# A change to a kernel

A Trainium2 kernel in raw Bass. Each change is traced through the code before it is run; then its result is given, and at the end why.

## The inputs

From the reference program:

~~~python
D_MODEL = 1024
BATCH = 1
SEQ = 1024
DEPTH = 1
DEC_BATCH = 8
DEC_SEQ = 4
PAST_LEN = 512
PAGE_SIZE = 128
HEAD_DIM = 64
MIX_W = D_MODEL
RW_W = MIX_W // 2
ATT_W = MIX_W - RW_W
RW_HEADS = RW_W // HEAD_DIM
ATT_HEADS = ATT_W // HEAD_DIM
IDX_HEADS = 4
IDX_DIM = 64
MAX_TOPK = 256
Q_BLOCK = 128
W_LORA = 64
A_LORA = 64
G_LORA = 128
GN_EPS = 64e-5
LN_EPS = 1e-5
D_FF = 11 * D_MODEL // 4
CONV_W = 3
NUM_BUCKETS = 32
MAX_DISTANCE = 128
DEEPNORM_ALPHA = (2 * DEPTH) ** 0.25
DEEPNORM_BETA = (8 * DEPTH) ** -0.25
SHIFT_COLS = 3 * RW_W + W_LORA + A_LORA + G_LORA
ATT_COLS = 3 * ATT_W + IDX_HEADS * IDX_DIM + IDX_DIM + IDX_HEADS
IN_COLS = SHIFT_COLS + ATT_COLS
kernel_name = 'rwkv7_dsa_hybrid_step'
~~~

The reference program's inputs, by name, type and shape:

~~~text
x_prompt: float32 [1, 1024, 1024]
x_sample: float32 [8, 4, 1024]
cache_k: float32 [1, 40, 128, 8, 64]
cache_v: float32 [1, 40, 128, 8, 64]
cache_kidx: float32 [1, 40, 128, 64]
page_table: int32 [8, 4]
state_wkv: float32 [1, 8, 8, 64, 64]
state_shift: float32 [1, 8, 1, 1792]
state_conv: float32 [1, 8, 2, 2816]
rel_bias: float32 [32, 8]
w_in: float32 [1, 1024, 3652]
shift_mu: float32 [1, 1792]
rw_w0: float32 [1, 512]
rw_w_up: float32 [1, 64, 512]
rw_a0: float32 [1, 512]
rw_a_up: float32 [1, 64, 512]
rw_g_up: float32 [1, 128, 512]
rw_k_k: float32 [1, 512]
rw_k_a: float32 [1, 512]
rw_r_k: float32 [1, 8, 64]
rw_gn_g: float32 [1, 512]
rw_gn_b: float32 [1, 512]
w_out: float32 [1, 1024, 1024]
ln1_g: float32 [1, 1024]
ln1_b: float32 [1, 1024]
ffn_w_up: float32 [1, 1024, 5632]
ffn_conv_w: float32 [1, 3, 2816]
ffn_conv_b: float32 [1, 2816]
ffn_w_down: float32 [1, 2816, 1024]
ln2_g: float32 [1, 1024]
ln2_b: float32 [1, 1024]
~~~

## The kernel

This version passes the check below. Parts that the changes do not touch are left out, as marked.

~~~python
import math
from contextlib import ExitStack
import numpy as np
import concourse.bass as bass
from concourse import mybir
F32 = mybir.dt.float32
F16 = mybir.dt.float16
I32 = mybir.dt.int32
U32 = mybir.dt.uint32
ALU = mybir.AluOpType
ACT = mybir.ActivationFunctionType
AX = mybir.AxisListType
P = 128
DM = 1024
T = 1024
NB, NT = 8, 4
NS = NB * NT
TOK = T + NS
KT = DM // P
D = 64
H = 8
HP = H // 2
TQ = T // P
IH = 4
PAST = 512
# ... lines 26 to 29 left out
FF = 2816
FT = FF // P
# ... lines 32 to 36 left out
SLAB = 256
XS, WSC = 16.0, 256.0
UN = 1.0 / (XS * WSC)
# ... lines 40 to 45 left out
MX0 = XT0 + KT * TOK
WR0 = MX0 + KT * TOK
NRING, NSTAGE = 4, 2
SW = KT * SLAB
WS0 = WR0 + NRING * SW
CO0 = WS0 + NSTAGE * SW
G0 = CO0 + 1700
END = 53200
SL_QI, SL_KI, SL_V, SL_Q, SL_K, SL_RW, SL_OUT = 0, 1, 2, 4, 6, 8, 15
SL_UP = SL_OUT + 4
SL_DN = SL_UP + FT
DN_G = (8, 8, 6)
NSLAB = SL_DN + 4 * len(DN_G)
def off(j):
    return P * j * (j + 1) // 2
class Banks:
    def __init__(self):
        self.names, self.by, self.nth = {}, [], []
    def add(self, name, by):
        assert name not in self.names
        self.names[name] = len(self.by)
        self.nth.append(self.by.count(by) + 1)
        self.by.append(by)
    def number(self, name):
        return self.names[name]
# ... lines 71 to 106 left out
def plan_banks():
    b = Banks()
    b.last_of_slab = {}
    def cols(slab, halves=(0, 1), by=("act", "act")):
        for m in halves:
            for n in range(3):
                b.add(("col", slab, m, n), by[m])
        b.last_of_slab[slab] = len(b.by) - 1
    def token_rows(slab, by, first=1, ahead=None):
# ... lines 116 to 120 left out
        b.last_of_slab[slab] = len(b.by) - 1
# ... lines 122 to 125 left out
    for n, (j, k0) in enumerate(INDEX_BLOCKS):
# ... lines 127 to 141 left out
    for kind, u in att_order():
# ... lines 143 to 238 left out
def ln1_order():
    steps = []
    for t in range(TQ + 1 + 2):
# ... lines 242 to 245 left out
        if t >= 2:
            steps.append(("t1", t - 2))
        if t == TQ:
            steps += [("up", (0, 0)), ("up", (1, 0))]
        if t == TQ + 1:
# ... lines 251 to 256 stand in the diff
    token_rows(SL_OUT, "dve", OUT_EARLY)
    token_rows(SL_OUT + 1, "dve")
    for kind, t in ln1_order():
        if kind == "t1":
# ... lines 261 to 266 left out
        for w in (SL_OUT + 2, SL_OUT + 3):
            b.add(("part", w) if kind == "part" else ("row", w, t), "dve")
            b.last_of_slab[w] = len(b.by) - 1
    for f in range(FT):
# ... lines 271 to 278 stand in the diff
            for pair in (0, TQ, *range(1, TQ // 2)):
                b.add(("dn", n, pair), "dve")
# ... lines 281 to 313 left out
CONST_AT, N_CONST = {}, 0
# ... lines 315 to 322 left out
    before, upto = j < t, j <= t
# ... lines 324 to 331 left out
    same = j // NT == t // NT
# ... lines 333 to 338 left out
RCONST_AT, N_RCONST = {}, 0
# ... lines 340 to 342 left out
def step_kernel(nc, i, o):
    ctx = ExitStack()
    with ctx:
        arena = ctx.enter_context(nc.sbuf_tensor("arena", [P, END], F32))
        banks = [ctx.enter_context(nc.psum_tensor(f"bank{n}", [P, 512], F32)) for n in range(8)]
        def sem(name):
            return ctx.enter_context(nc.semaphore(name))
        def words(at, *shape):
            n = int(np.prod(shape))
            a = arena[:, at:at + n]
            if len(shape) == 2:
                return a.rearrange("p (a b) -> p a b", b=shape[1])
            if len(shape) == 3:
                return a.rearrange("p (a b c) -> p a b c", b=shape[1], c=shape[2])
            if len(shape) == 4:
                return a.rearrange("p (a b c d) -> p a b c d", b=shape[1], c=shape[2], d=shape[3])
            return a
        def halves(at, *shape):
            n = int(np.prod(shape))
            a = arena[:, at:at + n // 2].bitcast(F16)
            if len(shape) == 2:
                return a.rearrange("p (a b) -> p a b", b=shape[1])
            return a
        XH, XL = halves(XT0, KT, TOK), halves(XT0 + KT * TOK // 2, KT, TOK)
        half = KT // 2 * TOK
        MXH = [halves(MX0 + q * half, KT // 2, TOK) for q in range(2)]
        MXL = [halves(MX0 + q * half + half // 2, KT // 2, TOK) for q in range(2)]
# ... lines 370 to 378 stand in the diff
            cursor[0] += int(np.prod(shape))
            assert cursor[0] <= G0
            return words(at, *shape)
        CON = const(N_CONST)
        def con(name, *shape):
            at, n = CONST_AT[name]
# ... lines 385 to 390 left out
        PAR = const(N_PAR)
        MU, W0, A0, KKP, KAP, RKP, GNG, GNB = (
            PAR[:, a:a + n] for a, n in ((0, 14), (14, 4), (18, 4), (22, 4), (26, 4), (30, 4), (34, 4), (38, 4)))
        CW = PAR[:, 42:42 + 4 * FT].rearrange("p (a f) -> p a f", a=4)
        SSH = PAR[:, 130:130 + RWT * NB].rearrange("p (a b) -> p a b", b=NB)
        SCV = PAR[:, 242:242 + FT * NB * 2].rearrange("p (a b) -> p a b", b=NB * 2)
# ... lines 397 to 401 left out
        SMALL = const(64)
        BITC = const(1)
        OMMU, W0H, A0H, KAPH, OMKAH, GNEPS = const(RWT), const(4), const(4), const(4), const(4), const(1)
        QT = words(G0, HP, TOK)
        KTT = words(G0 + HP * TOK, HP, TOK)
# ... lines 407 to 428 left out
        QIB = words(G0 + HP * TOK + NB // 2 * PAST, NB // 2, 2 * NT * IH)
# ... lines 430 to 440 left out
        SKB = [words(WR0 + q * SW, PG, HP, P) for q in range(4)]
        SVB = [words(WR0 + q * SW, PG, H * D) for q in range(4)]
        SP = words(WS0, 2, LS)
# ... lines 444 to 452 left out
        slab_in = [sem(f"slab_in{s}") for s in range(NSTAGE)]
        slab_hi, slab_scaled, slab_lo = sem("slab_hi"), sem("slab_scaled"), sem("slab_lo")
        filled = sem("filled")
        freed = {"act": sem("freed_by_act"), "dve": sem("freed_by_dve")}
# ... lines 457 to 480 left out
        plan = plan_banks()
        def bank(name):
            return banks[plan.number(name) % 8]
        def open_bank(pe, name):
            n = plan.number(name)
            if n >= 8:
                pe.wait_ge(freed[plan.by[n - 8]], plan.nth[n - 8])
            return banks[n % 8]
        def wait_job(eng, name):
            eng.wait_ge(filled, plan.number(name) + 1)
            return bank(name)
        def emptied(eng, name):
            n = plan.number(name)
            eng.wait_ge(freed[plan.by[n]], plan.nth[n])
        outs = [0]
        def out_dma(eng, dst, src):
            outs[0] += 1
            return eng.dma_start(dst, src).then_inc(outs_done, 16)
# ... lines 499 to 638 left out
        KS, RS, THA, SG = (region(HT) for _ in range(4))
# ... lines 640 to 649 left out
        VS, BE, GA = (region(HT) for _ in range(3))
# ... lines 651 to 1249 left out
        def rw_vector(dve, link):
# ... lines 1251 to 1483 left out
            def zmxl(_):
                dve.wait_ge(zfo_ready, 1)
                dve.wait_ge(zfo_hi, 1)
                dve.scalar_tensor_tensor(MXL[0][:, :, T:TOK], ZFO, XS, MXH[0][:, :, T:TOK], ALU.mult, ALU.subtract).then_inc(z_done, 1)
# ... lines 1488 to 1495 left out
        def rw_gpsimd(pool, split):
# ... lines 1497 to 1504 left out
            def level_products(i, l):
                if l <= 3:
                    pool.wait_ge(filled, plan.number(("p", i, l, 1)) + 1)
# ... lines 1508 to 1512 left out
            def zwt(_):
                emptied(pool, ("ztl", 0))
                pool.wait_ge(filled, plan.number(("zload", 0, HP - 1)) + 1)
# ... lines 1516 to 1518 left out
            def step(kind, *at):
                if kind in steps:
                    steps[kind](*at)
            return step
        X1 = words(G0, TQ + 1, DM)
# ... lines 1524 to 1542 stand in the diff
        conv_ready, silu_ready, cn_ready = sem("conv_ready"), sem("silu_ready"), sem("cn_ready")
        hh_ready, hl_ready = sem("hh_ready"), sem("hl_ready")
        dn_slab_used = sem("dn_slab_used")
        def sampled_up(a, first, n):
# ... lines 1547 to 1553 stand in the diff
        def late_sync(sp, load_slab):
            emptied(sp, ("y", NI - 1))
            sp.dma_start(X1[:, X1E:TQ, :], i["x"][P * X1E:T].rearrange("(t p) n -> p t n", p=P)).then_inc(resid_in, 16)
            sp.dma_start(X1[0:NS, TQ, :], i["x"][T:TOK]).then_inc(resid_in, 16)
            load_slab(SL_OUT + 2)
            sp.dma_start(LN1P.rearrange("p a b -> p (a b)"), i["ln1"].broadcast_to([P, 2 * DM])).then_inc(ln1_in, 16)
            load_slab(SL_OUT + 3)
            sp.wait_ge(wkv_out, 16 * HP)
            for w in range(SL_UP, SL_UP + 4):
                load_slab(w)
            for t in range(TQ + 1):
# ... lines 1565 to 1580 stand in the diff
                tn = P if t < TQ else NS
                sp.wait_ge(ln_done, TQ + 1 + n + 1)
                out_dma(sp, o["y"][P * t:P * t + tn], (Y2[:, t, :] if t < TQ else Y2S[0:NS]))
        def late_tensor(pe, mm, rows, cols, sample_part, sample_sum, token_rows, out_halves):
# ... lines 1585 to 1590 left out
            for kind, t in ln1_order():
# ... lines 1592 to 1609 left out
                for q in range(2):
                    b = open_bank(pe, ("t1", t, q))
                    for k in range(4):
                        last = nc.tensor.transpose(b[:, P * k:P * k + tn], X1[0:tn, t, P * (4 * q + k):P * (4 * q + k) + P],
# ... lines 1614 to 1625 stand in the diff
                r = w % NRING
                two = n < 3
                name, odd = (("dn", n, t // 2), t % 2) if two else (("dn", n, t), 0)
# ... lines 1629 to 1635 stand in the diff
                    last.then_inc(dn_slab_used, 1)
                if g == last_g and (odd or not two):
                    last.then_inc(filled, 1)
            def down_part(n, g):
                w, f0, kn = SL_DN + len(DN_G) * n + g, sum(DN_G[:g]), DN_G[g]
# ... lines 1641 to 1647 stand in the diff
                        last = mm(b[s, 0:SLAB], a, x[:, k, :], i < 4, i >= 3 * FT - 4)
                if g == last_g:
                    last.then_inc(filled, 1)
            def down_sum(n):
                emptied(pe, ("dp", n))
                b = open_bank(pe, ("dn", n, TQ))
                mm(b[0:NS, 0:SLAB], SUM4, PARTD[:, n % 2, :], True, True).then_inc(filled, 1)
            for n in range(3):
# ... lines 1656 to 1662 stand in the diff
                        if g == last_g and t == 1:
                            down_sum(n)
            pe.wait_ge(slab_lo, NSLAB)
            for g in range(len(DN_G)):
                down_part(3, g)
            for t in DOWN_TILES:
                if t == TQ:
                    down_sum(3)
# ... lines 1671 to 1676 stand in the diff
            for kind, t in ln1_order():
                if kind == "part":
                    continue
                if kind == "up":
                    f, n = t
                    b = wait_job(act, ("col", SL_UP + f, 0, n))
                    act.activation(UPB[:, f % 2, 2 + CH3 * n:2 + CH3 * n + CH3], b[:, 0:CH3], ACT.Copy, scale=UN).then_inc(freed["act"], 1)
                    continue
                tn = P if t < TQ else NS
                if kind == "row":
                    act.wait_ge(ln_var, t + 1)
                    act.activation(LNS[0:tn, 16:17], LNS[0:tn, 15:16], ACT.Sqrt).then_inc(ln_std, 1)
                    continue
                for q in range(2):
                    b = wait_job(act, ("t1", t, q))
# ... lines 1692 to 1699 stand in the diff
                    act.wait_ge(cn_ready, f - 1)
                u = UPB[:, f % 2, :]
                for n in range(2 if f < UP_EARLY else 0, 3):
                    b = wait_job(act, ("col", w, 0, n))
                    if n < 2:
                        act.activation(u[:, 2 + CH3 * n:2 + CH3 * n + CH3], b[:, 0:CH3], ACT.Copy,
                                       scale=UN).then_inc(freed["act"], 1)
                    else:
# ... lines 1708 to 1722 stand in the diff
                tn = P if t < TQ else NS
                act.wait_ge(ln_var, TQ + 1 + n + 1)
                act.activation(LNS[0:tn, 16:17], LNS[0:tn, 15:16], ACT.Sqrt).then_inc(ln_std, 1)
        def layer_norm(dve, link, x, done, par):
# ... lines 1727 to 1730 left out
            dve.tensor_scalar(LNS[0:tn, 15:16], LNS[0:tn, 13:14], 1.0, LN_EPS / ALPHA ** 2, ALU.mult, ALU.add).then_inc(ln_var, 1)
# ... lines 1732 to 1734 left out
            dve.scalar_tensor_tensor(x, x, LNS[0:tn, 17:18], par[0:tn, 1, :], ALU.mult, ALU.add).then_inc(ln_done, 1)
        def late_vector(dve, link):
            dve.wait_ge(resid_in, 16)
            def residual(n, t):
# ... lines 1739 to 1741 left out
                dve.scalar_tensor_tensor(x, b[0:tn, 0:SLAB], UN / ALPHA, x, ALU.mult, ALU.add).then_inc(freed["dve"], 1)
            def part(n):
                b = wait_job(dve, ("part", SL_OUT + n))
                if n >= 2:
                    dve.wait_ge(filled, plan.number(("row", SL_OUT + n - 2, TQ)) + 1)
                dve.tensor_copy(PARTO[:, n % 2, :], b[:, 0:SLAB]).then_inc(freed["dve"], 1)
# ... lines 1748 to 1755 left out
            for kind, t in ln1_order():
# ... lines 1757 to 1769 left out
                for q in range(2):
                    b = wait_job(dve, ("t1", t, q))
                    dve.wait_ge(x1_hi, 2 * t + q + 1)
                    s = (slice(None), slice(4 * q, 4 * q + 4), slice(P * t, P * t + tn))
# ... lines 1774 to 1780 stand in the diff
                link(dve.tensor_copy(sampled_up(u, 0, 2), SCV[:, f, :].rearrange("p (b x) -> p b x", x=2)))
# ... lines 1782 to 1792 stand in the diff
                for n in range(3):
                    b = wait_job(dve, ("col", w, 1, n))
                    c0 = CH3 * n
                    cn = CH3 if n < 2 else T - 2 * CH3
                    ins = dve.scalar_tensor_tensor(HF[:, f % 2, c0:c0 + cn], b[:, 0:cn], UN, SIL[:, c0:c0 + cn], ALU.mult, ALU.mult)
                    if n == 2:
                        ins = dve.scalar_tensor_tensor(HF[:, f % 2, T:TOK].rearrange("p (b t) -> p b t", t=NT),
# ... lines 1800 to 1809 stand in the diff
                c = slice(SLAB * n, SLAB * n + SLAB)
                b = wait_job(dve, ("dp", n))
                if n >= 2:
                    dve.wait_ge(filled, plan.number(("dn", n - 2, TQ)) + 1)
                dve.tensor_copy(PARTD[:, n % 2, :], b[:, 0:SLAB]).then_inc(freed["dve"], 1)
                for i, t in enumerate((0, TQ, *range(1, TQ // 2)) if n < 3 else DOWN_TILES):
# ... lines 1816 to 1822 left out
                    dve.scalar_tensor_tensor(x, src, UN / ALPHA, x, ALU.mult, ALU.add).then_inc(freed["dve"], 1)
                    if n == 3:
                        emptied(dve, ("dn", n, t))
                        layer_norm(dve, link, Y2[:, t, :] if t < TQ else Y2S[0:NS], TQ + 1 + i, LN2P)
# ... lines 1827 to 1845 stand in the diff
            late_sync(sp, load_slab)
        def stages_tensor(pe, mm, rows, cols, sample_part, sample_sum, token_rows, qk, transposes, values):
            def out_halves(w, ks, ts):
                r = w % NRING
                if ks[0] == 4:
                    pe.wait_ge(heads_lo, len(UNITS))
                    pe.wait_ge(aos_lo, 1)
                    pe.wait_ge(slab_lo, w + 1)
                for t in ts:
                    tn = P if t < TQ else NS
                    b = open_bank(pe, ("row", w, t)) if ks[0] == 4 else bank(("row", w, t))
                    for k in ks:
                        hi, lo = MXH[k // 4][:, k % 4, P * t:P * t + tn], MXL[k // 4][:, k % 4, P * t:P * t + tn]
# ... lines 1859 to 1877 left out
        def stages_vector(dve, rw, link):
            for step in rw_order():
                rw(*step)
            dve.sem_inc(mx_ready, 1)
# ... lines 1882 to 1900 left out
        def _(sp):
            def load_slab(w):
                if w >= NSTAGE:
                    sp.wait_ge(slab_hi, w - NSTAGE + 1)
                    sp.wait_ge(slab_lo, w - NSTAGE + 1)
                sp.dma_start(STG[w % NSTAGE], i["slabs"][w]).then_inc(slab_in[w % NSTAGE], 16)
# ... lines 1907 to 1958 left out
        def _(pe):
            def mm(out, lhsT, rhs, start, stop):
                return nc.tensor.matmul(out, lhsT, rhs, start=start, stop=stop, skip_group_check=True)
# ... lines 1962 to 1965 left out
            def sbias(k):
                k0, kn = ((0, PAST), (PAST, NS))[k]
# ... lines 1968 to 1979 left out
            def cols(w, ms=(0, 1), ns=range(3)):
                pe.wait_ge(slab_lo, w + 1)
                r = w % NRING
                for m in ms:
                    for n in ns:
                        b = open_bank(pe, ("col", w, m, n))
                        last = three(b[:, 0:CH3], [(WH[r][:, k, P * m:P * m + P], WL[r][:, k, P * m:P * m + P],
                                                    XH[:, k, CH3 * n:CH3 * n + CH3], XL[:, k, CH3 * n:CH3 * n + CH3])
                                                   for k in range(KT)], CH3)
                        last.then_inc(filled, 1)
# ... lines 1990 to 2019 left out
            xh, xl = (lambda k: XH[:, k, :]), (lambda k: XL[:, k, :])
# ... lines 2021 to 2124 left out
            def link(ins):
                chain[0] += 1
                ins.then_inc(act_chain, 1)
                act.wait_ge(act_chain, chain[0])
# ... lines 2129 to 2132 left out
            def split(w):
                s, r = w % NSTAGE, w % NRING
                act.wait_ge(slab_in[s], 16 * (w // NSTAGE + 1))
                if w >= NRING:
                    slab_free(act, w - NRING)
                act.activation(WH[r].rearrange("p a b -> p (a b)"), STG[s], ACT.Copy, scale=WSC).then_inc(slab_hi, 1)
                act.activation(STG[s], STG[s], ACT.Copy, scale=WSC).then_inc(slab_scaled, 1)
            rw_n = [0]
            def cols(w, dst, ms=(0, 1)):
                for m in ms:
                    for n in range(3):
                        b = wait_job(act, ("col", w, m, n))
                        if dst is None:
                            k = rw_n[0]
                            if k >= 4:
                                act.wait_ge(rwst_out[k % 4], 16 * (k // 4))
                            d = RWST[:, k % 4, :]
                            rw_n[0] += 1
                        else:
                            d = dst(m)[:, CH3 * n:CH3 * n + CH3]
                        act.activation(d, b[:, 0:CH3], ACT.Copy, scale=UN).then_inc(freed["act"], 1)
# ... lines 2154 to 2245 left out
        def _(dve):
            chain = [0]
            def link(ins):
                chain[0] += 1
                ins.then_inc(dve_chain, 1)
                dve.wait_ge(dve_chain, chain[0])
# ... lines 2252 to 2278 left out
            for (j, k0, kn) in IJ:
                for h in range(IH):
# ... lines 2281 to 2285 left out
                    else:
                        ins = dve.scalar_tensor_tensor(d, src, wt, d, ALU.mult, ALU.add)
# ... lines 2288 to 2309 left out
            def select(tiles):
                n = len(tiles)
                col = lambda k: SMALL[:, n * k:n * k + n]
# ... lines 2313 to 2363 left out
            for kind, u in att_order():
# ... lines 2365 to 2368 left out
                if kind == "lg":
# ... lines 2370 to 2374 left out
                    for qq in range(ps[-1][2] + 1):
                        for h2 in range(2):
                            r = 2 * u + h2
                            b = wait_job(dve, ("lg", j, 2 * hp + h2, qq))
                            for n, (k0, kn, q, c) in enumerate(ps):
                                if q == qq:
                                    m = MB[:, u % 2, h2, 0:kn] if n == 0 else IX[:, off(j) + k0:off(j) + k0 + kn]
                                    ins = dve.tensor_tensor_reduce(
# ... lines 2383 to 2416 left out
            def split(w):
                s, r = w % NSTAGE, w % NRING
                pool.wait_ge(slab_scaled, w + 1)
                pool.tensor_tensor(WL[r].rearrange("p a b -> p (a b)"), STG[s],
                                   WH[r].rearrange("p a b -> p (a b)"), ALU.subtract).then_inc(slab_lo, 1)
# ... lines 2422 to 2451 left out
def lay_out(v):
# ... lines 2453 to 2455 left out
    slab = lambda m: m.reshape(-1, P, m.shape[1]).transpose(1, 0, 2)
    w_in, up, down = w["w_in"][0], w["ffn_w_up"][0], w["ffn_w_down"][0]
    q0 = SHIFT
    k0, v0 = q0 + H * D, q0 + 2 * H * D
    qi0 = q0 + 3 * H * D
    ki0 = qi0 + IH * D
    slabs = np.zeros((NSLAB, P, KT, SLAB), np.float32)
    slabs[SL_QI] = slab(w_in[:, qi0:ki0])
# ... lines 2464 to 2467 left out
    for n in range(2):
        for s, c0 in ((SL_V, v0), (SL_Q, q0), (SL_K, k0)):
            slabs[s + n] = slab(w_in[:, c0 + SLAB * n:c0 + SLAB * n + SLAB])
    for n in range(7):
        slabs[SL_RW + n] = slab(w_in[:, SLAB * n:SLAB * n + SLAB])
# ... lines 2473 to 2480 stand in the diff
            slabs[SL_DN + len(DN_G) * n + g, :, 0:kn] = slab(down[P * k:P * (k + kn), SLAB * n:SLAB * n + SLAB])
            k += kn
    par = [tiles(w["shift_mu"][0]), tiles(w["rw_w0"][0]), tiles(w["rw_a0"][0]), tiles(w["rw_k_k"][0]), tiles(w["rw_k_a"][0]),
           tiles(w["rw_r_k"][0].reshape(-1)), tiles(w["rw_gn_g"][0]), tiles(w["rw_gn_b"][0])]
# ... lines 2485 to 2509 left out
    last = got["prw"].reshape(SHIFT, TOK)
# ... lines 2511 to 2518 left out
    return tuple(np.ascontiguousarray(a) for a in out)
def kernel(**inputs):
# ... lines 2521 to 2524 left out
    ins = {name: nc.dram_tensor(name, a.shape, mybir.dt.from_np(a.dtype), kind="ExternalInput").ap()
# ... lines 2526 to 2530 left out
~~~

## The check

Each version is built for the chip and then run in the instruction-level simulator with its race detector on. The run must end, and the outputs must be finite and agree with the reference within bounds. A version can fail by a data race, a semaphore race, a deadlock, NaN or inf, wrong values, a read of memory that it has not written, or a refusal by the build. The simulator fills memory that was never written with NaN and refuses most reads of bytes that still belong to an earlier tile.

## Change 1, to the kernel above

~~~diff
--- before.py
+++ after.py
@@ -251,6 +251,15 @@
             steps += [("up", (0, 1)), ("up", (1, 1))]
     return steps
 UP_EARLY = 2
+UP_PLAIN = 3
+TH2, TC = TOK // 2, TOK // 4
+HKEEP, HSPILL = 5, 11
+DOWN_ORDER = (*range(HKEEP), *range(HKEEP + HSPILL, FT), *range(HKEEP, HKEEP + HSPILL))
+UP_PRODUCTS = (("a", "x11"), ("d", "t3"), ("c", "t1"), ("b", "t2"), ("a", "x21"), ("d", "t4"), ("c", "x22"))
+UP_GROUPS = ((0, 2), (2, 4), (4, 6), (6, 7))
+UP_BANKS = (("b", "dve"), ("a", "act"), ("d", "dve"), ("c", "dve"))
+def h_slot(f):
+    return f + 6 if f < HKEEP else (f - HKEEP) % 6
 OUT_EARLY = 5
 DOWN_TILES = (0, TQ, *range(1, TQ))
 def late_banks(b, cols, token_rows):
@@ -271,8 +280,13 @@
         if f < UP_EARLY:
             b.add(("col", SL_UP + f, 0, 2), "act")
             cols(SL_UP + f, (1,), by=("act", "dve"))
+        elif f < UP_PLAIN:
+            cols(SL_UP + f, by=("act", "dve"))
         else:
-            cols(SL_UP + f, by=("act", "dve"))
+            for name, by in UP_BANKS:
+                for n in range(2):
+                    b.add((name + "up", f, n), by)
+            b.last_of_slab[SL_UP + f] = len(b.by) - 1
     for n in range(4):
         b.add(("dp", n), "dve")
         if n < 3:
@@ -370,9 +384,19 @@
         WH = [halves(WR0 + s * SW, KT, SLAB) for s in range(NRING)]
         WL = [halves(WR0 + s * SW + SW // 2, KT, SLAB) for s in range(NRING)]
         STG = [words(WS0 + s * SW, KT * SLAB) for s in range(NSTAGE)]
-        HB = [MX0 + TOK * f if f < 8 else G0 + TOK * (f - 8) for f in range(FT)]
+        UP0 = G0 + TOK * HSPILL
+        HB = [G0 + TOK * h_slot(f) for f in range(FT)]
         HH = [halves(HB[f], TOK) for f in range(FT)]
         HL = [halves(HB[f] + TOK // 2, TOK) for f in range(FT)]
+        HDA = [HB[f] if not 0 <= f - HKEEP < HSPILL else MX0 + TOK * (f - HKEEP) if f - HKEEP < 8 else UP0 + TOK * (f - HKEEP - 8)
+              for f in DOWN_ORDER]
+        HDH = [halves(a, TOK) for a in HDA]
+        HDL = [halves(a + TOK // 2, TOK) for a in HDA]
+        UWH = [halves(WR0 + 2 * SW * r, 7 * 512) for r in range(2)]
+        UWL = [halves(WR0 + 2 * SW * r + 7 * 256, 7 * 512) for r in range(2)]
+        TH = [halves(MX0 + 4 * TH2 * q, 4, TH2) for q in range(4)]
+        THL = [halves(MX0 + 4 * TH2 * q + 2 * TH2, 4, TH2) for q in range(4)]
+        TF = [words(G0 + 4 * TH2 * q, 4, TH2) for q in range(3)]
         cursor = [CO0]
         def const(*shape):
             at = cursor[0]
@@ -1524,19 +1548,28 @@
         LN1P = words(G0 + (TQ + 1) * DM, 2, DM)
         PARTO = words(G0 + (TQ + 3) * DM, 2, SLAB)
         UPW = 2 + T + NB * (NT + 2)
-        UP0 = G0 + TOK * (FT - 8)
-        UPB = words(UP0, 2, UPW)
-        T1 = words(UP0 + 2 * UPW, UPW)
-        SIL = words(UP0 + 3 * UPW, UPW)
-        HF = words(UP0 + 4 * UPW, 2, TOK)
-        CN = words(UP0 + 4 * UPW + 2 * TOK, FT, 2 * (NB + 1))
-        LNS = words(UP0 + 4 * UPW + 2 * TOK + FT * 2 * (NB + 1), 24)
+        UQ1, UQ7, UQ5, UQ = (words(UP0 + TH2 * k, TH2) for k in range(4))
+        US = words(UP0 + 4 * TH2, 3 * 512)
+        UB0 = UP0 + 4 * TH2 + 3 * 512
+        UPB = words(UB0, 2, UPW)
+        T1 = words(UB0 + 2 * UPW, UPW)
+        SIL = words(UB0 + 3 * UPW, UPW)
+        HF = words(UB0 + 4 * UPW, 2, TOK)
+        CN = words(UB0 + 4 * UPW + 2 * TOK, FT, 2 * (NB + 1))
+        LNS = words(UB0 + 4 * UPW + 2 * TOK + FT * 2 * (NB + 1), 24)
         Y2 = words(XT0, TQ, DM)
-        Y2S = words(UP0, DM)
-        LN2P = words(UP0 + DM, 2, DM)
-        PARTD = words(UP0 + 3 * DM, 2, SLAB)
-        assert (TQ + 3) * DM + 2 * SLAB <= UP0 - G0 and 3 * DM + 2 * SLAB <= END - UP0
+        Y2S = words(UB0, DM)
+        LN2P = words(UB0 + DM, 2, DM)
+        PARTD = words(UB0 + 3 * DM, 2, SLAB)
+        assert (TQ + 3) * DM + 2 * SLAB <= UB0 - G0 and 3 * DM + 2 * SLAB <= 4 * UPW
+        assert UB0 + 4 * UPW + 2 * TOK + FT * 2 * (NB + 1) + 24 <= END and (HSPILL - 8) * TOK <= UB0 - UP0
         x1d = nc.dram_tensor("x1d", [TOK, DM], F32, kind="Internal").ap()
+        hd = nc.dram_tensor("hd", [HSPILL, P, TOK], F32, kind="Internal").ap()
+        h_out, tp_chain = sem("h_out"), sem("tp_chain")
+        h_in = [sem(f"h_in{q}") for q in range(3)]
+        tf_ready, t3f_ready, t_hi, t3_hi, t_lo, t3_lo = (sem(n) for n in ("tf_ready", "t3f_ready", "t_hi", "t3_hi", "t_lo", "t3_lo"))
+        part_filled, part_read, q_ready, c22_ready = (sem(n) for n in ("part_filled", "part_read", "q_ready", "c22_ready"))
+        sums_ready, uw_hi, uw_lo, h_ready = (sem(n) for n in ("sums_ready", "uw_hi", "uw_lo", "h_ready"))
         resid_in, ln1_in, ln2_in = sem("resid_in"), sem("ln1_in"), sem("ln2_in")
         ln_var, ln_std, ln_done = sem("ln_var"), sem("ln_std"), sem("ln_done")
         x1_out, x1_hi = sem("x1_out"), sem("x1_hi")
@@ -1547,7 +1580,9 @@
             return a[:, T + 2:UPW].rearrange("p (b x) -> p b x", x=NT + 2)[:, :, first:first + n]
         def slab_free(act, w):
             k, g = divmod(w - SL_DN, len(DN_G))
-            if w < SL_DN or g == len(DN_G) - 1:
+            if SL_DN - NRING <= w < SL_DN:
+                act.wait_ge(filled, plan.last_of_slab[SL_DN - (2 if w % NRING < 2 else 1)] + 1)
+            elif w < SL_DN or g == len(DN_G) - 1:
                 act.wait_ge(filled, plan.last_of_slab[w] + 1)
             else:
                 act.wait_ge(dn_slab_used, (len(DN_G) - 1) * k + g + 1)
@@ -1565,16 +1600,29 @@
                 tn = P if t < TQ else NS
                 sp.wait_ge(ln_done, t + 1)
                 sp.dma_start(x1d[P * t:P * t + tn], X1[0:tn, t, :]).then_inc(x1_out, 16)
-            for w in range(SL_UP + 4, SL_DN + NRING):
+            for w in range(SL_UP + 4, SL_DN + 3):
+                f = w - SL_UP - 5
+                if 0 <= f - HKEEP < HSPILL:
+                    sp.wait_ge(hl_ready, f + 1)
+                    sp.dma_start(hd[f - HKEEP], arena[:, HB[f]:HB[f] + TOK]).then_inc(h_out, 16)
                 load_slab(w)
-            sp.wait_ge(cn_ready, FT)
-            out_dma(sp, o["conv"], CN)
+            def reload(q, f0, fn, at):
+                sp.dma_start(words(at, fn, TOK), hd[f0:f0 + fn].rearrange("f p n -> p f n")).then_inc(h_in[q], 16)
             sp.wait_ge(filled, plan.last_of_slab[SL_DN - 1] + 1)
+            sp.wait_ge(h_out, 16 * HSPILL)
+            reload(0, 0, 5, MX0)
+            load_slab(SL_DN + 3)
+            reload(1, 5, 3, MX0 + 5 * TOK)
+            sp.wait_ge(hl_ready, FT)
+            reload(2, 8, HSPILL - 8, UP0)
             sp.wait_ge(x1_out, 16 * (TQ + 1))
-            sp.wait_ge(hl_ready, FT)
             sp.dma_start(Y2, x1d[0:T].rearrange("(t p) n -> p t n", p=P)).then_inc(resid_in, 16)
             sp.dma_start(Y2S[0:NS], x1d[T:TOK]).then_inc(resid_in, 16)
             sp.dma_start(LN2P.rearrange("p a b -> p (a b)"), i["ln2"].broadcast_to([P, 2 * DM])).then_inc(ln2_in, 16)
+            sp.wait_ge(cn_ready, FT)
+            out_dma(sp, o["conv"], CN)
+            for w in range(SL_DN + NRING, NSLAB):
+                load_slab(w)
             for w in range(SL_DN + NRING, NSLAB):
                 load_slab(w)
             for n, t in enumerate(DOWN_TILES):
@@ -1614,12 +1662,43 @@
                                                    IDN[0:tn, 0:tn])
                     last.then_inc(filled, 1)
             emptied(pe, ("t1", TQ, 1))
-            for f in range(FT):
+            for f in range(UP_PLAIN):
                 if f < UP_EARLY:
                     cols(SL_UP + f, (0,), (2,))
                     cols(SL_UP + f, (1,))
                 else:
                     cols(SL_UP + f)
+            moving = {"x11": (XH, XL, 0, 0), "x21": (XH, XL, 4, 0), "x22": (XH, XL, 4, TH2)}
+            for q in range(4):
+                moving[f"t{q + 1}"] = (TH[q], THL[q], 0, 0)
+            def up_products(f):
+                i = f - UP_PLAIN
+                wh, wl = UWH[f % 2], UWL[f % 2]
+                for c, (name, rhs) in enumerate(UP_PRODUCTS):
+                    xh, xl, k0, t0 = moving[rhs]
+                    if c in (0, 2, 4):
+                        pe.wait_ge(uw_lo, 3 * i + c // 2 + 1)
+                    if c == 6:
+                        pe.wait_ge(slab_lo, SL_UP + f + 1)
+                    if i == 0 and c == 1:
+                        pe.wait_ge(t3_lo, 1)
+                    if i == 0 and c in (2, 3, 5):
+                        pe.wait_ge(t_lo, (1, 2, None, 3)[c - 2])
+                    for n in range(2):
+                        if c < 4:
+                            b = open_bank(pe, (name + "up", f, n))
+                        else:
+                            b = bank((name + "up", f, n))
+                            pe.wait_ge(part_read, 6 * i + 2 * (c - 4) + n + 1)
+                        s = slice(t0 + TC * n, t0 + TC * n + TC)
+                        for k in range(4):
+                            w = slice(512 * c + P * k, 512 * c + P * k + P)
+                            mm(b[:, 0:TC], wh[:, w], xh[:, k0 + k, s], c < 4 and k == 0, False)
+                            mm(b[:, 0:TC], wh[:, w], xl[:, k0 + k, s], False, False)
+                            last = mm(b[:, 0:TC], wl[:, w], xh[:, k0 + k, s], False, k == 3)
+                        last.then_inc(part_filled if c < 3 else filled, 1)
+            for f in range(UP_PLAIN, FT):
+                up_products(f)
             last_g = len(DN_G) - 1
             def down(n, g, t):
                 w, f0, kn = SL_DN + len(DN_G) * n + g, sum(DN_G[:g]), DN_G[g]
@@ -1629,7 +1708,7 @@
                 b = open_bank(pe, name) if g == 0 and not odd else bank(name)
                 out = b[:, SLAB * odd:SLAB * odd + SLAB]
                 for k in range(kn):
-                    hi, lo = HH[f0 + k][:, P * t:P * t + P], HL[f0 + k][:, P * t:P * t + P]
+                    hi, lo = HDH[f0 + k][:, P * t:P * t + P], HDL[f0 + k][:, P * t:P * t + P]
                     for m, (a, x) in enumerate(((hi, WH[r]), (hi, WL[r]), (lo, WH[r]))):
                         last = mm(out, a, x[:, k, :], g == 0 and k == 0 and m == 0 and not odd, g == last_g and k == kn - 1 and m == 2)
                 if two and g < last_g and t == TQ - 1:
@@ -1641,7 +1720,7 @@
                 r = w % NRING
                 b = open_bank(pe, ("dp", n)) if g == 0 else bank(("dp", n))
                 for k in range(kn):
-                    hi, lo = HH[f0 + k][:, T:TOK], HL[f0 + k][:, T:TOK]
+                    hi, lo = HDH[f0 + k][:, T:TOK], HDL[f0 + k][:, T:TOK]
                     for m, (a, x) in enumerate(((hi, WH[r]), (hi, WL[r]), (lo, WH[r]))):
                         i = 3 * (f0 + k) + m
                         s = slice(NS * (i % 4), NS * (i % 4) + NS)
@@ -1656,7 +1735,11 @@
                 for g, kn in enumerate(DN_G):
                     pe.wait_ge(slab_lo, SL_DN + len(DN_G) * n + g + 1)
                     if n == 0:
-                        pe.wait_ge(hl_ready, sum(DN_G[:g]) + kn)
+                        mine = DOWN_ORDER[sum(DN_G[:g]):sum(DN_G[:g]) + kn]
+                        pe.wait_ge(hl_ready, max(mine) + 1)
+                        for q, f in enumerate((HKEEP, HKEEP + 5, HKEEP + 8)):
+                            if f in mine:
+                                pe.wait_ge(h_in[q], 16)
                     down_part(n, g)
                     for t in range(TQ):
                         down(n, g, t)
@@ -1671,6 +1754,9 @@
                     continue
                 for g in range(len(DN_G)):
                     down(3, g, t)
+        def up_source(f, g):
+            st = STG[(SL_UP + f) % NSTAGE]
+            return (st[:, 0:1024], US[:, 0:1024], st[:, 1024:2048], US[:, 1024:1536])[g]
         def late_scalar(act, link, split):
             for w in (SL_OUT + 2, SL_OUT + 3, SL_UP, SL_UP + 1):
                 split(w)
@@ -1692,8 +1778,33 @@
                     act.activation(XH[:, 4 * q:4 * q + 4, P * t:P * t + tn],
                                    b.rearrange("p (k t) -> p k t", k=4)[:, :, 0:tn], ACT.Copy, scale=XS).then_inc(x1_hi, 1)
             split(SL_UP + 2)
-            split(SL_UP + 3)
-            for f in range(FT):
+            def token_hi(q):
+                act.wait_ge(t3f_ready if q == 2 else tf_ready, 1 if q == 2 else (1, 2, None, 3)[q])
+                act.activation(TH[q], TF[(0, 1, 2, 0)[q]], ACT.Copy).then_inc(t3_hi if q == 2 else t_hi, 1)
+            def up_scale(f):
+                w = SL_UP + f
+                act.wait_ge(slab_in[w % NSTAGE], 16 * (w // NSTAGE + 1))
+                act.activation(STG[w % NSTAGE], STG[w % NSTAGE], ACT.Copy, scale=WSC).then_inc(slab_scaled, 1)
+            def up_hi(f):
+                act.wait_ge(sums_ready, f - UP_PLAIN + 1)
+                for g, (c0, c1) in enumerate(UP_GROUPS):
+                    if f < UP_PLAIN + 2:
+                        act.wait_ge(filled, plan.last_of_slab[SL_UP + 2 * (f - UP_PLAIN)] + 1)
+                    elif g == 0:
+                        act.wait_ge(part_filled, 6 * (f - UP_PLAIN - 2) + 4)
+                    else:
+                        act.wait_ge(filled, plan.number(("bdc"[g - 1] + "up", f - 2, 1)) + 1)
+                    ins = act.activation(UWH[f % 2][:, 512 * c0:512 * c1], up_source(f, g), ACT.Copy)
+                    ins.then_inc(uw_hi if g < 3 else slab_hi, 1)
+            def up_silu(f):
+                act.wait_ge(conv_ready, f + 1)
+                act.activation(SIL[:, 0:UPW - 2], T1[:, 0:UPW - 2], ACT.Silu).then_inc(silu_ready, 1)
+            def up_hh(f):
+                act.wait_ge(h_ready, f - UP_PLAIN + 1)
+                if f >= HKEEP + 6:
+                    act.wait_ge(h_out, 16 * (f - HKEEP - 5))
+                act.activation(HH[f], HF[:, f % 2, :], ACT.Copy, scale=XS).then_inc(hh_ready, 1)
+            for f in range(UP_PLAIN):
                 w = SL_UP + f
                 if f >= 2:
                     act.wait_ge(conv_ready, f - 1)
@@ -1708,15 +1819,56 @@
                         act.activation(u[:, 2 + 2 * CH3:2 + T], b[:, 0:T - 2 * CH3], ACT.Copy, scale=UN)
                         act.activation(sampled_up(u, 2, NT), b[:, T - 2 * CH3:CH3].rearrange("p (b t) -> p b t", t=NT),
                                        ACT.Copy, scale=UN).then_inc(freed["act"], 1)
+                if f == 0:
+                    token_hi(0)
+                    token_hi(1)
+                    token_hi(2)
+                if f == 2:
+                    token_hi(3)
                 if f:
                     emptied(act, ("col", w - 1, 1, 2))
-                act.wait_ge(conv_ready, f + 1)
-                act.activation(SIL[:, 0:UPW - 2], T1[:, 0:UPW - 2], ACT.Silu).then_inc(silu_ready, 1)
+                up_silu(f)
                 emptied(act, ("col", w, 1, 2))
-                if f == 8:
+                if f == 0:
                     act.wait_ge(x1_out, 16 * (TQ + 1))
                 act.activation(HH[f], HF[:, f % 2, :], ACT.Copy, scale=XS).then_inc(hh_ready, 1)
-                split(w + NRING)
+                if f == 0:
+                    up_scale(UP_PLAIN)
+                if f == 1:
+                    up_hi(UP_PLAIN)
+                    up_scale(UP_PLAIN + 1)
+                if f == 2:
+                    up_hi(UP_PLAIN + 1)
+            for f in range(UP_PLAIN, FT):
+                i = f - UP_PLAIN
+                if i:
+                    act.wait_ge(q_ready, 2 * i)
+                for k, (name, dst) in enumerate((("a", UQ1), ("d", UQ7), ("c", UQ5))):
+                    if i and k == 1:
+                        act.wait_ge(c22_ready, i)
+                    for n in range(2):
+                        act.wait_ge(part_filled, 6 * i + 2 * k + n + 1)
+                        act.activation(dst[:, TC * n:TC * n + TC], bank((name + "up", f, n))[:, 0:TC], ACT.Copy,
+                                       scale=UN).then_inc(part_read, 1)
+                if f + 2 < FT:
+                    up_scale(f + 2)
+                if i:
+                    up_silu(f - 1)
+                act.wait_ge(hl_ready, f - 1)
+                for n in range(2):
+                    b = wait_job(act, ("aup", f, n))
+                    act.activation(HF[:, f % 2, TC * n:TC * n + TC], b[:, 0:TC], ACT.Copy, scale=UN).then_inc(freed["act"], 1)
+                if i:
+                    up_hh(f - 1)
+                if f + 2 < FT:
+                    up_hi(f + 2)
+                elif f + 2 == FT:
+                    split(SL_DN)
+            split(SL_DN + 1)
+            up_silu(FT - 1)
+            up_hh(FT - 1)
+            for w in range(SL_DN + 2, SL_DN + NRING):
+                split(w)
             for w in range(SL_DN + NRING, NSLAB):
                 split(w)
             for n, t in enumerate(DOWN_TILES):
@@ -1774,7 +1926,44 @@
                     dve.scalar_tensor_tensor(XL[s], b.rearrange("p (k t) -> p k t", k=4)[:, :, 0:tn], XS, XH[s],
                                              ALU.mult, ALU.subtract).then_inc(freed["dve"], 1)
             link(dve.memset(UPB[:, :, 0:2], 0.0))
-            for f in range(FT):
+            def token_sum(q, terms):
+                ins = dve.scalar_tensor_tensor(TF[q], terms[0][0], 1.0, terms[0][1], ALU.mult, ALU.subtract)
+                for x, op in terms[1:]:
+                    link(ins)
+                    ins = dve.scalar_tensor_tensor(TF[q], TF[q], 1.0, x, ALU.mult, op)
+                ins.then_inc(tf_ready, 1)
+            def token_lo(q, buf, n):
+                dve.wait_ge(t_hi, n)
+                dve.scalar_tensor_tensor(THL[q], TF[buf], 1.0, TH[q], ALU.mult, ALU.subtract).then_inc(t_lo, 1)
+            def up_sums(f):
+                w, st = SL_UP + f, STG[(SL_UP + f) % NSTAGE]
+                a11, a21, a12, a22 = (st[:, 512 * q:512 * q + 512] for q in range(4))
+                s1, s2, s4 = (US[:, 512 * q:512 * q + 512] for q in range(3))
+                dve.wait_ge(slab_scaled, w + 1)
+                if f > UP_PLAIN:
+                    dve.wait_ge(slab_lo, w)
+                link(dve.scalar_tensor_tensor(s1, a21, 1.0, a22, ALU.mult, ALU.add))
+                link(dve.scalar_tensor_tensor(s2, s1, 1.0, a11, ALU.mult, ALU.subtract))
+                dve.scalar_tensor_tensor(s4, a12, 1.0, s2, ALU.mult, ALU.subtract)
+                link(dve.scalar_tensor_tensor(a21, a11, 1.0, a21, ALU.mult, ALU.subtract))
+                dve.sem_inc(sums_ready, 1)
+            def up_conv(f):
+                u = UPB[:, f % 2, :]
+                link(dve.tensor_scalar(T1[:, 0:UPW - 2], u[:, 0:UPW - 2], CW[:, 0, f:f + 1], CW[:, 3, f:f + 1], ALU.mult, ALU.add))
+                link(dve.scalar_tensor_tensor(T1[:, 0:UPW - 2], u[:, 1:UPW - 1], CW[:, 1, f:f + 1], T1[:, 0:UPW - 2],
+                                              ALU.mult, ALU.add))
+                dve.scalar_tensor_tensor(T1[:, 0:UPW - 2], u[:, 2:UPW], CW[:, 2, f:f + 1], T1[:, 0:UPW - 2],
+                                         ALU.mult, ALU.add).then_inc(conv_ready, 1)
+            def up_hl(f):
+                dve.wait_ge(hh_ready, f + 1)
+                dve.scalar_tensor_tensor(HL[f], HF[:, f % 2, :], XS, HH[f], ALU.mult, ALU.subtract).then_inc(hl_ready, 1)
+            dve.wait_ge(x1_out, 16 * (TQ + 1))
+            emptied(dve, ("t1", TQ, 1))
+            quarter = lambda a, k, t: a[:, 4 * k:4 * k + 4, TH2 * t:TH2 * t + TH2]
+            token_sum(0, ((quarter(XH, 0, 1), quarter(XH, 0, 0)), (quarter(XL, 0, 1), ALU.add), (quarter(XL, 0, 0), ALU.subtract)))
+            dve.wait_ge(tf_ready, 1)
+            token_sum(1, ((quarter(XH, 1, 1), TF[0]), (quarter(XL, 1, 1), ALU.add)))
+            for f in range(UP_PLAIN):
                 w, u = SL_UP + f, UPB[:, f % 2, :]
                 if f >= 2:
                     dve.wait_ge(cn_ready, f - 1)
@@ -1782,11 +1971,7 @@
                 emptied(dve, ("col", w, 0, 2))
                 if f:
                     dve.wait_ge(silu_ready, f)
-                link(dve.tensor_scalar(T1[:, 0:UPW - 2], u[:, 0:UPW - 2], CW[:, 0, f:f + 1], CW[:, 3, f:f + 1], ALU.mult, ALU.add))
-                link(dve.scalar_tensor_tensor(T1[:, 0:UPW - 2], u[:, 1:UPW - 1], CW[:, 1, f:f + 1], T1[:, 0:UPW - 2],
-                                              ALU.mult, ALU.add))
-                dve.scalar_tensor_tensor(T1[:, 0:UPW - 2], u[:, 2:UPW], CW[:, 2, f:f + 1], T1[:, 0:UPW - 2],
-                                         ALU.mult, ALU.add).then_inc(conv_ready, 1)
+                up_conv(f)
                 dve.wait_ge(silu_ready, f + 1)
                 if f >= 2:
                     dve.wait_ge(hh_ready, f - 1)
@@ -1800,10 +1985,64 @@
                                                        b[:, cn:CH3].rearrange("p (b t) -> p b t", t=NT), UN,
                                                        sampled_up_shifted(SIL), ALU.mult, ALU.mult)
                     ins.then_inc(freed["dve"], 1)
-                dve.wait_ge(hh_ready, f + 1)
-                if f == 8:
-                    dve.wait_ge(x1_out, 16 * (TQ + 1))
-                dve.scalar_tensor_tensor(HL[f], HF[:, f % 2, :], XS, HH[f], ALU.mult, ALU.subtract).then_inc(hl_ready, 1)
+                up_hl(f)
+                if f == 0:
+                    token_lo(0, 0, 1)
+                    up_sums(UP_PLAIN)
+                if f == 1:
+                    token_lo(1, 1, 2)
+                    dve.wait_ge(t_lo, 2)
+                    token_sum(0, ((quarter(XH, 1, 0), TF[1]), (quarter(XL, 1, 0), ALU.add)))
+                    token_lo(3, 0, 3)
+                    up_sums(UP_PLAIN + 1)
+            def up_h(f):
+                dve.wait_ge(silu_ready, f + 1)
+                emptied(dve, ("cup", f, 1))
+                emptied(dve, ("aup", f, 1))
+                h = HF[:, f % 2, :]
+                dve.scalar_tensor_tensor(h[:, 0:T], SIL[:, 0:T], 1.0, h[:, 0:T], ALU.mult, ALU.mult)
+                hs = h[:, T:TOK].rearrange("p (b t) -> p b t", t=NT)
+                dve.scalar_tensor_tensor(hs, sampled_up_shifted(SIL), 1.0, hs, ALU.mult, ALU.mult).then_inc(h_ready, 1)
+            for f in range(UP_PLAIN, FT):
+                i, u = f - UP_PLAIN, UPB[:, f % 2, :]
+                dve.wait_ge(cn_ready, f - 1)
+                dve.tensor_copy(sampled_up(u, 0, 2), SCV[:, f, :].rearrange("p (b x) -> p b x", x=2))
+                if i:
+                    emptied(dve, ("cup", f - 1, 1))
+                for n in range(2):
+                    s = slice(TC * n, TC * n + TC)
+                    b = wait_job(dve, ("bup", f, n))
+                    dve.wait_ge(part_read, 6 * i + n + 1)
+                    dve.scalar_tensor_tensor(UQ[:, s], b[:, 0:TC], UN, UQ1[:, s], ALU.mult, ALU.add).then_inc(freed["dve"], 1)
+                emptied(dve, ("bup", f, 1))
+                dve.sem_inc(q_ready, 2)
+                dve.wait_ge(part_read, 6 * i + 6)
+                link(dve.scalar_tensor_tensor(UQ5, UQ5, 1.0, UQ, ALU.mult, ALU.add))
+                pn = T - TH2
+                dve.scalar_tensor_tensor(u[:, 2 + TH2:2 + T], UQ5[:, 0:pn], 1.0, UQ7[:, 0:pn], ALU.mult, ALU.add)
+                by_entry = lambda a: a[:, pn:TH2].rearrange("p (b t) -> p b t", t=NT)
+                dve.scalar_tensor_tensor(sampled_up(u, 2, NT), by_entry(UQ5), 1.0, by_entry(UQ7), ALU.mult,
+                                         ALU.add).then_inc(c22_ready, 1)
+                if i:
+                    up_h(f - 1)
+                if f + 2 < FT:
+                    up_sums(f + 2)
+                for n in range(2):
+                    b = wait_job(dve, ("dup", f, n))
+                    dve.scalar_tensor_tensor(u[:, 2 + TC * n:2 + TC * n + TC], b[:, 0:TC], UN, UQ[:, TC * n:TC * n + TC],
+                                             ALU.mult, ALU.add).then_inc(freed["dve"], 1)
+                if i:
+                    up_hl(f - 1)
+                for n in range(2):
+                    b = wait_job(dve, ("cup", f, n))
+                    c0 = TH2 + TC * n
+                    dve.scalar_tensor_tensor(HF[:, f % 2, c0:c0 + TC], b[:, 0:TC], UN, UQ[:, TC * n:TC * n + TC],
+                                             ALU.mult, ALU.add).then_inc(freed["dve"], 1)
+                emptied(dve, ("dup", f, 1))
+                dve.wait_ge(c22_ready, i + 1)
+                up_conv(f)
+            up_h(FT - 1)
+            up_hl(FT - 1)
             dve.wait_ge(resid_in, 16 * 5)
             dve.wait_ge(ln2_in, 16)
             for n in range(4):
@@ -1827,19 +2066,47 @@
         def sampled_up_shifted(a):
             return a[:, T + 2:UPW].rearrange("p (b x) -> p b x", x=NT + 2)[:, :, 0:NT]
         def late_gpsimd(pool, split):
+            chain = [0]
+            def pool_link(ins):
+                chain[0] += 1
+                ins.then_inc(tp_chain, 1)
+                pool.wait_ge(tp_chain, chain[0])
             split(SL_OUT + 2)
             split(SL_OUT + 3)
             split(SL_UP)
             split(SL_UP + 1)
             split(SL_UP + 2)
-            split(SL_UP + 3)
+            pool.wait_ge(x1_out, 16 * (TQ + 1))
+            emptied(pool, ("t1", TQ, 1))
+            quarter = lambda a, k, t: a[:, 4 * k:4 * k + 4, TH2 * t:TH2 * t + TH2]
+            pool_link(pool.tensor_tensor(TF[2], quarter(XH, 1, 1), quarter(XH, 0, 1), ALU.subtract))
+            pool_link(pool.tensor_tensor(TF[2], TF[2], quarter(XL, 1, 1), ALU.add))
+            pool.tensor_tensor(TF[2], TF[2], quarter(XL, 0, 1), ALU.subtract).then_inc(t3f_ready, 1)
+            def up_lo(f):
+                for g, (c0, c1) in enumerate(UP_GROUPS):
+                    if g < 3:
+                        pool.wait_ge(uw_hi, 3 * (f - UP_PLAIN) + g + 1)
+                    else:
+                        pool.wait_ge(slab_hi, SL_UP + f + 1)
+                    s = slice(512 * c0, 512 * c1)
+                    pool.tensor_tensor(UWL[f % 2][:, s], up_source(f, g), UWH[f % 2][:, s],
+                                       ALU.subtract).then_inc(uw_lo if g < 3 else slab_lo, 1)
             for f in range(FT):
                 u = UPB[:, f % 2, :]
-                emptied(pool, ("col", SL_UP + f, 0, 2))
+                if f < UP_PLAIN:
+                    emptied(pool, ("col", SL_UP + f, 0, 2))
+                else:
+                    pool.wait_ge(c22_ready, f - UP_PLAIN + 1)
                 pool.tensor_copy(CN[:, f, 0:2], u[:, T:T + 2])
                 pool.tensor_copy(CN[:, f, 2:].rearrange("p (b x) -> p b x", x=2), sampled_up(u, NT, 2)).then_inc(cn_ready, 1)
-                split(SL_UP + f + NRING)
-            for w in range(SL_DN + NRING, NSLAB):
+                if f == 0:
+                    pool.wait_ge(t3_hi, 1)
+                    pool.tensor_tensor(THL[2], TF[2], TH[2], ALU.subtract).then_inc(t3_lo, 1)
+                if 0 < f < FT - 2:
+                    up_lo(f + 2)
+                if f == FT - 2:
+                    split(SL_DN)
+            for w in range(SL_DN + 1, NSLAB):
                 split(w)
         def stages_sync(sp, load_slab):
             rw_sync(sp, load_slab)
@@ -2473,8 +2740,13 @@
     for n in range(4):
         slabs[SL_OUT + n] = slab(w["w_out"][0][:, SLAB * n:SLAB * n + SLAB])
     for f in range(FT):
-        slabs[SL_UP + f, :, :, 0:P] = slab(up[:, P * f:P * f + P])
-        slabs[SL_UP + f, :, :, P:SLAB] = slab(up[:, FF + P * f:FF + P * f + P])
+        conv, lin = slab(up[:, P * f:P * f + P]), slab(up[:, FF + P * f:FF + P * f + P])
+        if f < UP_PLAIN:
+            slabs[SL_UP + f, :, :, 0:P], slabs[SL_UP + f, :, :, P:SLAB] = conv, lin
+        else:
+            quarters = np.stack([lin[:, 0:4], conv[:, 0:4], lin[:, 4:8], conv[:, 4:8]], 1)
+            slabs[SL_UP + f] = quarters.reshape(P, KT, SLAB)
+    down = np.concatenate([down[P * f:P * f + P] for f in DOWN_ORDER])
     for n in range(4):
         k = 0
         for g, kn in enumerate(DN_G):
~~~

### Trace

**Step 1. The hunks in order.**
- Plan constants: `UP_PLAIN = 3`, `DOWN_ORDER`, `UP_PRODUCTS`, and `UP_BANKS`, which gives eight banks per up slab from f=3.
- Memory map: `HB` moves into 11 slots at G0. `HDA`/`HDH`/`HDL` serve the down products, `UWH`/`UWL` use the ring, `TH`/`THL` use MX0, and `TF` uses G0.
- Late buffers: `UQ*` and `US` at UP0, then `UB0` for UPB, T1, SIL, HF, CN, LNS. New DRAM `hd` and new semaphores.
- `slab_free`: a special case for the last four up slabs.
- `late_sync`: spills, reloads, Y2 loads, the conv output, down slab loads.
- PE: `up_products`; the down phase reads `HDH`/`HDL`.
- Act, DVE, Pool: token sums, weight sums, partial evacuation, the new h pipeline.
- `lay_out`: quartered up slabs, reordered down rows.

**Step 2. Is the seven-product algebra right?**
The quarters give a11=lin low k, a21=conv low, a12=lin high, a22=conv high. The chunks are a11, a11−a21, s1=a21+a22, s2=s1−a11, a12, a22, s4=a12−s2. The token terms are t1=B12−B11, t2=B22−t1, t3=B22−B12, t4=B21−t2.
- Bank a: a11·B11 + a12·B21 = C11.
- UQ = s2·t2 + a11·B11.
- dup: UQ + s3·t3 + a22·t4 = C21.
- cup: UQ + s1·t1 + s4·B22 = C12.
- UQ + UQ5 + UQ7 = C22.

All four match Winograd's form.

**Step 3. Do bank numbers and counts agree?**
The plan order per f is b, a, d, c. PE signals `filled` for c=3 (b), 4 (a), 5 (d), 6 (c), the same order. DVE frees b, d, c and act frees a, also in plan order. For f=4, `open_bank` looks at n−8, the same name at f=3. For the second products, `part_read, 6 * i + 2 * (c - 4) + n + 1` gives 1,2 / 3,4 / 5,6 at i=0 and 109..114 at i=18. Act increments it in the order a, d, c. Only the first product passes start, so the later one accumulates on set bits.

**Step 4. Can the weight buffers be overwritten early?**
f=3 uses r=1, ring slots 2 and 3. The last user is slab 19 (19%4=3), and the wait is `last_of_slab[SL_UP]`. f=4 uses slots 0 and 1, slabs 20 and 21, with a wait on `SL_UP + 2`. From f=5, group 0 waits for part_filled 6(i−2)+4, and the others for b, d, c of f−2. `US` is rewritten only after `dve.wait_ge(slab_lo, w)`. At the tail, slab 41 takes slot 1, `slab_free(37)` has 37%4=1 and so waits for f=20; slots 2 and 3 wait for f=21. These are ordered.

**Step 5. Tokens and h slots.**
`TF` spans 6336 words from G0, and h slot 6 begins at 6336, so HH[0] does not touch it. The second use of TF[0] follows t_hi≥2 and t_lo≥2. HH[11] reuses slot 0 after `h_out` 16; HH[16] reuses slot 5 after 16·6, when f=10 is spilled. Several `h_out` DMAs may be in flight on this shared semaphore, so a partial count such as 16 need not prove that the first spill landed: the Trainium skill's page on DMA says two in-flight DMAs on one semaphore can fill each other's count. That is a possible weakness. Spill 5 is issued when hl_ready reaches 6, long before act reaches HH[11].

**Step 6. Does the loop drain without a cycle?**
Middle trip f=10, i=7. Act waits q_ready 14, set by DVE at f=9. It reads the partials, scales slab 12, then waits conv_ready 10, from the end of DVE's f=9. It then needs hl_ready 9 from `up_hl(8)`, issued in DVE's f=9. DVE's `up_h(9)` needs silu_ready 10, which act gives before any h wait. `up_hh(9)` waits h_ready 7. Pool's `up_lo(12)` follows c22_ready 8. At the start, DVE's `token_lo(3, 0, 3)` waits on act's f=2 `token_hi(3)`, which needs only slab 21's act banks and earlier work. At the end, `split(SL_DN)` needs f=20's products, which no later act work feeds. No cycle appears.

**Step 7. Is Y2S loaded over live UPB?**
The wait for cn_ready FT now follows the Y2S DMA. `load_slab(SL_DN + 3)` comes before it and waits slab_lo≥SL_DN+2=43, that is, Pool's split of slab 42, issued after the f=21 CN copies. The skill's queues are FIFO and each Q7 core keeps its own partitions, so the copies precede it. Reload 2 over UQ/US follows hl_ready FT and the last up products.

**Step 8. Down slab loads.**
SL_DN=41, NSLAB=53. After the diff, `late_sync` holds the added

`for w in range(SL_DN + NRING, NSLAB): load_slab(w)`

and directly below it the same loop, kept as context. Slabs 45..52 are therefore loaded twice. Does some wait make the second pass harmless?
- The first pass ends with 51 into STG[1] (after slab_hi, slab_lo ≥ 50) and 52 into STG[0] (after both ≥ 51, meaning slabs up to 50 are consumed).
- The second pass begins with 45 into STG[1], waiting for slab_hi, slab_lo ≥ 44. Both already exceed it, so it issues at once.
- Slab 51 in STG[1] has not been shown landed or consumed: sp never waits for slab_in[1] at 51, and nothing asks slab_hi ≥ 52.
- Act's `split(51)` waits slab_in[1] ≥ 16·26 and `slab_free(47)`, a down slab PE must first finish. It then reads and rewrites STG[1], and Pool reads it.

The DMA of slab 45 writes STG[1] with no order against the DMA of 51 or those accesses. The following 46..50 pass just as freely. The DMA page also says that DMAs of one queue are not ordered by it, so even the two writes race.

**Step 9. What else does the repetition do?**
slab_in[1] gets increments from 51 and 45 together, so act's wait for 416 could be met by a mixture. That is a secondary semaphore race. Slab 51 could also be read as slab 45, which would give wrong values. There is no hang, since all waits are ≥ and are passed.

**Step 10. Weighing.**
The up phase holds on the printed lines, with partial `h_out` waits as a mild doubt. The repeated load pass is unordered on every schedule: the overwriting DMA is issued right behind slab 52 and its write overlaps pending accesses of STG. The forecast is a data race on the staging buffers, with the slab_in semaphore race the nearest alternative.

Verdict before the run: it fails with a data race (chance of passing: 4 in 100).

### Result

The version failed with a data race.

~~~text
RaceCondition: Single-core race (core 0)
WRITE(arena) without proper synchronization with prior op WRITE(arena) that updates slab_in1 to 416, but this WRITE only waited on slab_in1 >= 400. Both are SDMA packets (numbered per (queue, engine) ring, over the whole run, in the order their producers registered them): prior is packets on HWDGE queue of SP (qSPDynamicHW) engines 0,1,2,3,4,5,6,7,8,9,10,11,12,13,14,15 (#281 on engine 0); current is packets on HWDGE queue of SP (qSPDynamicHW) engines 0,1,2,3,4,5,6,7,8,9,10,11,12,13,14,15 (#283 on engine 0): same ring (engine 0), but no packet from #281 up to (not including) #283 carries DMB or [cut]
Prior Instruction I-1368 :  SP DMACopy wait:S[slab_lo]>=50 out=[dt.float32@arena_set+27136:[[53200, 128], [1, 2048]]] in=[dt.float32@slabs_set+13369344:[[2048, 128], [1, 2048]]] queue=qSPDynamicHW mode=Copy oob_is_err=True cce_op=AluOpType.bypass single_packet=False ant_dge_precooked=True  update:S[slab_in1]+=16
Current Instruction I-1374 :  SP DMACopy wait:S[slab_lo]>=44 out=[dt.float32@arena_set+27136:[[53200, 128], [1, 2048]]] in=[dt.float32@slabs_set+11796480:[[2048, 128], [1, 2048]]] queue=qSPDynamicHW mode=Copy oob_is_err=True cce_op=AluOpType.bypass single_packet=False ant_dge_precooked=True  update:S[slab_in1]+=16
~~~

## Trying a fix

Step 8 found this. The prior write, waiting `slab_lo` >= 50, loads slab 51; the current one, waiting 44, reloads slab 45 into the same `STG[1]`, covered only to `slab_in1` 400. The repair drops the repeated loop in `late_sync`; the other loads occur once.

~~~diff
--- before.py
+++ after.py
@@ -1624,6 +1624,4 @@
             for w in range(SL_DN + NRING, NSLAB):
                 load_slab(w)
-            for w in range(SL_DN + NRING, NSLAB):
-                load_slab(w)
             for n, t in enumerate(DOWN_TILES):
                 tn = P if t < TQ else NS
~~~

With one pass, slabs 45 to 52 each load once, and `slab_hi` and `slab_lo` prove the staging half consumed. The semaphore totals match the waits in `split`. What could still be doubted: the partial `h_out` waits with several spills in flight, or `LN2P` loaded over `UPB` before `cn_ready` is awaited. The slab loads queued after each spill and Pool's order into `slab_lo` make both less likely. Chance of passing: 85 in 100.

The patched version passed the check.

The pass confirms that the repeated loop was the only fault the check meets here. It does not settle the shared `h_out` counts on a chip, where the patched version was not run. The patch cures the fault and gives up nothing: slabs 45 to 52 are loaded once, as the change intended. "The other loads occur once" partly rests on left-out lines, where the earlier slabs are loaded.

## Why change 1 failed

Step 8 and the try explain the race. The deciding rule comes from the message, and the Trainium skill's DMA page agrees: the place of two DMAs on one queue does not order their writes; here, with no barrier between them, it takes a wait that covers the first one's completion. Before the change the loop ran once, so `w` only rose, and `w - NSTAGE + 1` always covered the slab that last used the buffer.

A chip would be harmed too. Slab 45 can overwrite slab 51 before or during act's split. Wrong down weights can follow; this was not run on a chip.

The trace in hindsight. Step 8 decided it, with the right pair, slab 45 over slab 51 in `STG[1]`, and right counts. One phrase in step 6 is false: "It reads the partials, scales slab 12": `up_scale(12)` handles slab 19 + 12 = 31. Step 9's semaphore doubt comes from the same repeated loop and leaves with it. Step 5's doubt about the shared `h_out` drew no report: the patched version leaves those waits as they are and passed, which proves nothing for a chip.

To carry over. When a change moves a DMA load loop, check that the old copy is gone: a threshold wait such as `slab_lo >= w - NSTAGE + 1` protects a staging buffer only while `w` rises, and a replayed lower `w` passes at once.
